# A change to a kernel

A Trainium2 kernel in Tile for eight cores. Each change is traced through the code before it is run; then its result is given, and at the end why.

## The inputs

From the reference program:

~~~python
D_MODEL = 1024
BATCH = 1
SEQ = 512
DEPTH = 1
CHUNK = 64
RET_HEADS = 8
RET_QK_DIM = 64
RET_V_DIM = 128
DSA_HEADS = 8
DSA_HEAD_DIM = 64
DSA_KV_LATENT = 128
IDX_HEADS = 8
IDX_DIM = 64
IDX_TOPK = 256
Q_BLOCK = 128
N_BUCKETS = 32
MAX_DISTANCE = 128
N_GROUPS = 4
EXPERTS_PER_GROUP = 4
N_EXPERTS = N_GROUPS * EXPERTS_PER_GROUP
EXPERT_FF = 256
EXPERT_TOPK = 2
MOE_BLOCK = 4096
ROPE_BASE = 10000.0
NORM_EPS = 1e-6
GN_EPS = 1e-5
IN_SPLITS = (RET_HEADS * RET_QK_DIM, RET_HEADS * RET_QK_DIM, RET_HEADS * RET_V_DIM, RET_HEADS * RET_V_DIM,
             DSA_HEADS * DSA_HEAD_DIM, DSA_KV_LATENT, IDX_HEADS * IDX_DIM, IDX_DIM, IDX_HEADS)
D_IN = sum(IN_SPLITS)
kernel_name = "chunk_causal_retention_dsa_hmoe_block"
_drawn_inputs = setup_float32
def setup_float32(seed: int = 0) -> dict:
    key = jax.random.key(0)
    ks = jax.random.split(key, 24)
    f = jnp.float32
    L, D = DEPTH, D_MODEL
    RV = RET_HEADS * RET_V_DIM
    DV = DSA_HEADS * DSA_HEAD_DIM
    def nrm(k, shape, scale):
        return jax.random.normal(k, shape, f) * scale
    def gain(k, shape):
        return 1.0 + 0.05 * jax.random.normal(k, shape, f)
    return {
        "x": nrm(ks[0], (BATCH, SEQ, D), 1.0),
        "c": nrm(ks[1], (BATCH, D), 1.0),
        "w_ada": nrm(ks[2], (L, D, 6 * D), 0.5 * D ** -0.5),
        "b_ada": nrm(ks[3], (L, 6 * D), 0.01),
        "norm_mix_g": gain(ks[4], (L, D)),
        "w_in": nrm(ks[5], (L, D, D_IN), D ** -0.5),
        "ret_gn_g": gain(ks[6], (L, RV)),
        "dsa_kv_norm_g": gain(ks[7], (L, DSA_KV_LATENT)),
        "w_dsa_kv_up": nrm(ks[8], (L, DSA_KV_LATENT, 2 * DSA_HEAD_DIM), DSA_KV_LATENT ** -0.5),
        "rel_bias": nrm(ks[9], (N_BUCKETS, DSA_HEADS), 0.5),
        "w_ret_out": nrm(ks[10], (L, RV, D), RV ** -0.5),
        "w_dsa_out": nrm(ks[11], (L, DV, D), DV ** -0.5),
        "w_gate": nrm(ks[12], (L, D, 2 * D), D ** -0.5),
        "b_gate": nrm(ks[13], (L, 2 * D), 0.01),
        "w_o": nrm(ks[14], (L, D, D), D ** -0.5),
        "norm_ffn_g": gain(ks[15], (L, D)),
        "w_group_router": nrm(ks[16], (L, D, N_GROUPS), D ** -0.5),
        "b_group_router": nrm(ks[17], (L, N_GROUPS), 0.01),
        "w_expert_router": nrm(ks[18], (L, D, N_EXPERTS), D ** -0.5),
        "b_expert_router": nrm(ks[19], (L, N_EXPERTS), 0.01),
        "w_exp_gate": nrm(ks[20], (L, N_EXPERTS, D, EXPERT_FF), D ** -0.5),
        "w_exp_up": nrm(ks[21], (L, N_EXPERTS, D, EXPERT_FF), D ** -0.5),
        "w_exp_down": nrm(ks[22], (L, N_EXPERTS, EXPERT_FF, D), EXPERT_FF ** -0.5),
        "norm_final_g": gain(ks[23], (D,)),
    }
def setup_float32(seed=0):
    import zlib
    import numpy as np
    out = dict(_drawn_inputs(seed))
    spreads = {}
    factors = {'b_ada': 4.94,
     'norm_mix_g': 3.725,
     'ret_gn_g': 8.0,
     'dsa_kv_norm_g': 8.0,
     'rel_bias': 4.734,
     'b_gate': 8.0,
     'norm_ffn_g': 3.402,
     'b_group_router': 8.0,
     'b_expert_router': 35.953}
    for name, (base, spread) in spreads.items():
        noise = np.random.default_rng([zlib.crc32(name.encode()), seed]).standard_normal(out[name].shape)
        drawn = base * np.exp(spread * noise) if base else spread * noise
        out[name] = __import__('jax').numpy.asarray(drawn.astype(out[name].dtype))
    for name, factor in factors.items():
        out[name] = (out[name] * factor).astype(out[name].dtype)
    return out
def setup_inputs():
    return {k: jnp.asarray(v).astype(jnp.bfloat16) for k, v in setup_float32(0).items()}
~~~

## The kernel

This version passes the check below. Parts that the changes do not touch are left out, as marked.

~~~python
import math
import ml_dtypes
import numpy as np
import concourse.bass as bass
from concourse import mybir
AF = mybir.ActivationFunctionType
ALU = mybir.AluOpType
AX = mybir.AxisListType
BF = mybir.dt.bfloat16
F16 = mybir.dt.float16
F32 = mybir.dt.float32
I16 = mybir.dt.int16
ALL = [list(range(8))]
RING = ("core_a", "core_b", "hbm")
NEG = -30000.0
NBIAS = 584
ROUNDS = 4
LEVELS = 5 ** ROUNDS
def input_shard_spec():
    return {
        "c": (None, RING),
        "w_ada": (None, RING, None),
        "w_gate": (None, None, RING),
        "b_gate": (None, RING),
        "ret_gn_g": (None, RING),
        "w_exp_gate": (None, RING, None, None),
        "w_exp_up": (None, RING, None, None),
        "w_exp_down": (None, RING, None, None),
    }
def _rel_bucket(rel):
    n = np.abs(rel)
    nf = np.maximum(n, 1).astype(np.float32)
    large = 8 + (np.log(nf / np.float32(8)) / np.float32(math.log(128 / 8)) * np.float32(8)).astype(np.int32)
    large = np.minimum(large, 15)
    return (rel > 0).astype(np.int32) * 16 + np.where(n < 8, n, large)
def _tables():
# ... lines 37 to 39 left out
    E = np.zeros((128, 4, 128))
# ... lines 41 to 74 left out
    cos, sin = np.tile(np.cos(ang), (2, 1)), np.tile(np.sin(ang), (2, 1))
# ... lines 76 to 84 left out
    t["iota"] = np.tile(np.arange(8), (128, 1))
# ... lines 86 to 102 left out
    for h in range(8):
        lg = np.log(1.0 - 2.0 ** (-5.0 - h))
# ... lines 105 to 107 left out
        cs[h, 64:, 0:512], cs[h, 64:, 512:1024] = cos * gk, sin * gk
        cs[h, :, 1152:] = np.exp(lg * 128 * np.arange(4))
    hot = np.zeros((8, 32, NBIAS))
    m = np.arange(NBIAS)
    for c in range(8):
        hot[c, _rel_bucket(m - 455 - 8 * c), m] = 1
    gsel = np.zeros((8, 16, 256))
    for c in range(8):
        for e in range(2):
            gsel[c, 2 * c + e, e * 128 : (e + 1) * 128] = 1
    bf = ml_dtypes.bfloat16
    return blob, cols, E.reshape(128, 512)[:64].astype(np.float32), idb, cs.astype(np.float16), hot.astype(bf), gsel.astype(np.float16), coef.astype(np.float32)
SHARE = dict(
    rl="C8", wa2="C8", w2="C8", ys="D8", wvgg="D8", wa1="G4", hfg="I4", wA="E20", wo="E20", wdo="B8",
    P="G4", hid="G4", sl="H4", PT="I4", hb="I4", sd="H4",
    hf="f2a", u32="f2a", mixa="f2a", hgf="f2b", xn="f2b", mixb="f2b", ht="f2b", u2f="f2c", junk="f2c", vf="f2c", vm="f2d", xoT="f2g", Ef="f2e", gb="f2e",
)
def kernel(tc, ins, outs):
    nc = tc.nc
    V, S, G, T, SP = nc.vector, nc.scalar, nc.gpsimd, nc.tensor, nc.sync
# ... lines 128 to 135 left out
    scr = nc.dram_tensor("bias_scr", [8, NBIAS], BF)
    x, out = ins["x"], outs[0]
    x2 = x.rearrange("b s d -> (b s) d")
    out2 = out.rearrange("b s d -> (b s) d")
# ... lines 140 to 142 left out
    with ExitStack() as es:
        sb = es.enter_context(tc.sbuf_pool(name="sb", bufs=1))
        pp = es.enter_context(tc.psum_pool(name="pp", bufs=4))
        def st(shape, dt, name):
            return sb.tile(shape, dt, name=name, tag=SHARE.get(name, name))
        def ps(shape, name, dt=F32, tag="ps"):
            return pp.tile(shape, dt, name=name, tag=tag)
        m1 = st([128, 16], F32, "m1"); m1g = st([128, 8, 16], F32, "m1g")
        m2 = st([128, 32], F32, "m2"); m2g = st([128, 8, 32], F32, "m2g")
        dq_s = st([128, 8, 64], F16, "dq_s"); dq_r = st([128, 8, 64], F16, "dq_r")
        ikx = st([128, 64], F32, "ikx"); ikg = st([128, 8, 64], F32, "ikg")
        lax = st([128, 64], F16, "lax"); lag = st([128, 8, 64], F16, "lag")
        uo = st([128, 2, 8, 64], F16, "uo"); uG = st([128, 8, 8, 64], F16, "uG")
        rt_s = st([128, 8, 64], F16, "rt_s"); rt_r = st([128, 8, 64], F16, "rt_r")
        gt_s = st([128, 8, 2, 64], F16, "gt_s"); gt_r = st([128, 8, 2, 64], F16, "gt_r")
        u2 = [st([128, 4, 64], BF, f"u2{i}") for i in range(2)]; ug = [st([128, 8, 4, 64], BF, f"ug{i}") for i in range(2)]
        gT = st([16, 64], F16, "gT"); gTg = st([16, 8, 64], F16, "gTg")
        PCS = ((0, 4), (4, 6), (6, 8))
        yr = [st([128, 8, b - a, 64], BF, f"yr{i}") for i, (a, b) in enumerate(PCS)]
        os_ = st([64, 1024], BF, "os_"); w13 = st([128, 2, 2, 8, 256], BF, "w13")
        og = w13[0:64].rearrange("p a b k f -> p (a b k f)").rearrange("p (r d) -> p r d", r=8)
        cc = es.enter_context(tc.collective(
            replica_groups=ALL,
            shared_outs=[t[:] for t in (m1g, m2g, ikg, lag, uG, rt_r, dq_r, gt_r, ug[0], ug[1], gTg, yr[0], yr[1], yr[2])] + [og],
            sems=16))
        sems = list(cc.sems)
        def gather(dst, src, i):
            inc = cc.remote_dma_broadcast_einops(dst, src, remote_sem=sems[i], repeat="R p f -> S p R f")
            cc.wait_inc(sems[i], inc, acquire=[dst])
        def a2a(dst, src, i):
            inc = cc.remote_dma_broadcast_einops(dst, src, remote_sem=sems[i], rearrange="R p S f -> S p R f")
            cc.wait_inc(sems[i], inc, acquire=[dst])
        def gate(ap):
            G.memset(ap, 0.0)
        es.enter_context(tc.manual_schedule())
        identb = st([128, 128], BF, "identb")
# ... lines 179 to 196 left out
        wdkv, wiq, wik, wiw = wA[:, :, 0:128], wA[:, :, 128:640], wA[:, :, 640:704], wA[:, :, 704:712]
        for k in range(8):
            SP.dma_start(wA[:, k], win[:, k, 3584:4296])
        Ef = st([64, 512], F32, "Ef")
# ... lines 201 to 203 left out
        SP.dma_start(blob[:, :nc2], blob_d[:, :nc2])
        def C(nm_):
            a, n = cols[nm_]
            return blob[:, a:a + n]
# ... lines 208 to 211 left out
        hot = st([32, NBIAS], BF, "hot")
# ... lines 213 to 231 left out
        V.memset(lo[:], 0.0)
        def heat(n):
            wps = ps([128, 256], "wps", tag="lg")
            for _ in range(n):
                T.matmul(wps[:], warm[:, 0:128], warm[:], start=True, stop=True)
# ... lines 237 to 251 left out
        junk = st([128, 1024], BF, "junk")
# ... lines 253 to 265 left out
        wikw = st([128, 8, 2, 64], BF, "wikw")
# ... lines 267 to 269 left out
        xoT = st([128, 8, 64], F32, "xoT")
        S.copy(xoT[:], xop[:])
        vT = st([128, 96], F32, "vT")
        V.tensor_copy(vT[:], vps[:])
        ident = st([128, 128], F16, "ident")
        S.copy(ident[:], identb[:])
        dg = st([64, 64], F32, "dg")
        V.tensor_scalar(dg[:], identf[0:64, 0:64], rstd[:], None, op0=ALU.mult)
        rb = ps([128, 64], "rb")
        T.matmul(rb[:], onesf[0:64, :], dg[:], start=True, stop=True)
        heat(11)
        mod1 = st([128, 2, 8], F32, "mod1")
        V.tensor_reduce(mod1[:].rearrange("p s k -> p (s k)"), m1g[:].rearrange("p r m -> p m r"), axis=AX.X, op=ALU.add)
        V.tensor_tensor(mod1[:].rearrange("p s k -> p (s k)"), mod1[:].rearrange("p s k -> p (s k)"), vT[:, 32:48], op=ALU.add)
        gs1 = st([128, 8], F32, "gs1")
        V.scalar_tensor_tensor(gs1[:], mod1[:, 1], 1.0, vT[:, 8:16], op0=ALU.add, op1=ALU.mult)
        xn = st([128, 8, 64], F32, "xn")
        u32 = st([128, 8, 64], F32, "u32")
        for a in range(2):
            ks = slice(4 * a, 4 * a + 4)
            V.tensor_tensor(xn[:, ks], xoT[:, ks], rb[:].unsqueeze(1).to_broadcast([128, 4, 64]), op=ALU.mult)
        for a in range(2):
            ks = slice(4 * a, 4 * a + 4)
            for k in range(4 * a, 4 * a + 4):
                V.tensor_scalar(u32[:, k], xn[:, k], gs1[:, k:k + 1], mod1[:, 0, k:k + 1], op0=ALU.mult, op1=ALU.add)
            S.copy(uo[:, 0, ks], u32[:, ks])
            if a:
                V.tensor_copy(wikw[:, 4:8], wik[:, 4:8].unsqueeze(2).to_broadcast([128, 4, 2, 64]))
            (V if a else G).tensor_tensor(uo[:, 1, ks], u32[:, ks], uo[:, 0, ks], op=ALU.subtract)
        ikp = ps([128, 64], "ikp")
        ikord = [(a, k) for a in range(2) for k in range(8)]
        for j, (a, k) in enumerate(ikord):
            T.matmul(ikp[:], wikw[:, k].rearrange("p a b -> p (a b)"), uo[:, a, k], start=(j == 0), stop=(j == 15))
        S.copy(ikx[:], ikp[:])
        gather(ikg[:], ikx[:], 1)
        gather(uG[:].rearrange("p r k q -> p r (k q)"), uo[:, 0].rearrange("p k q -> p (k q)"), 2)
        gate(blob[0:1, nc2:nc2 + 2])
        def loadw(dst, src, nk, wid):
            for k in range(nk):
                for c in range(0, wid, 512):
                    SP.dma_start(dst[:, k, c:c + 512], src[:, k, c:c + 512])
        ikf = ikg[:].rearrange("p c (j i) -> p j c i", j=8)
        iwp = ps([64, 8], "iwp")
        for a in range(2):
# ... lines 314 to 331 left out
        for a, b in ((0, 512), (512, NBIAS)):
            up = ps([8, b - a], f"up{a}", tag="lg")
            T.matmul(up[:], relb[:], hot[:, a:b], start=True, stop=True)
            ups.append(up)
        ubs = st([8, NBIAS], BF, "ubs")
        S.copy(ubs[:, 0:512], ups[0][:])
        S.copy(ubs[:, 512:], ups[1][:])
        wvgg = st([128, 8, 4, 128], BF, "wvgg")
        wvg = wvgg[:, :, 0:2]
        wg = wvgg[:, :, 2:4].rearrange("p k a b -> p k (a b)")
        SP.dma_start(blob[:, nc2:], blob_d[:, nc2:])
        for s in range(2):
            for k in range(0, 8, 2):
                SP.dma_start(wvg[:, k:k + 2, s], win[:, k:k + 2, 1024 + s * 1024:2048 + s * 1024].rearrange("p k (c d) -> p k c d", c=8)[:, :, bass.ds(pid, 1), :].rearrange("p k o d -> p k (o d)"))
            if not s:
                cs = st([128, 1156], F16, "cs")
                SP.dma_start(cs[:], cs_d[bass.ds(pid, 1)].rearrange("o p f -> p (o f)"))
                gam = st([128, 4], F32, "gam")
                SP.dma_start(scr[:, :], ubs[:])
        ush = st([128, 512], BF, "ush")
        sv = scr[:, :]
        for jj in range(2):
            SP.dma_start(ush[64 * jj:64 * jj + 64], bass.AP(tensor=sv.tensor, offset=64 * jj, ap=[[1, 8], [NBIAS, 8], [1, 512]]))
        for a, b in ((0, 2), (2, 4), (4, 6), (6, 8)):
            SP.dma_start(wg[:, a:b], ins["w_gate"].rearrange("l (k p) d -> p (l k) d", p=128)[:, a:b])
        wxm = st([128, 3, 8], F32, "wxm")
        V.tensor_tensor(wxm[:], wx[:, 1:4], C("hm").unsqueeze(1).to_broadcast([128, 3, 8]), op=ALU.mult)
        wcol = st([128, 3], F32, "wcol")
        V.tensor_reduce(wcol[:], wxm[:], axis=AX.X, op=ALU.add)
        for t in range(1, 4):
            V.tensor_scalar(wsel[:, t, t], C("hq").unsqueeze(1).to_broadcast([128, 2, 16]), wcol[:, t - 1:t], None, op0=ALU.mult)
        rl = st([128, 4, 512], F32, "rl")
        scp = ps([128, 512], "scp")
        def spm(t):
            W = 128 * (t + 1)
            sp_ = ps([128, W], f"sp{t}", tag="lg")
            T.matmul(sp_[:], iqbd[:, t].rearrange("p a b c -> p (a b c)"), ikf[:, 0:2 * (t + 1)], start=True, stop=True)
            if t % 2:
                S.activation(rl[:, t, :W], sp_[:], AF.Relu)
            else:
                V.tensor_scalar(rl[:, t, :W], sp_[:], 0.0, None, op0=ALU.max)
        def scm(t):
            W = 128 * (t + 1)
            T.matmul(scp[:, :W], wsel[:, t].rearrange("p a b c -> p (a b c)"), rl[:, t, :W], start=(t == 3), stop=(t == 1))
# ... lines 376 to 397 left out
        vf = st([128, 512], F32, "vf")
# ... lines 399 to 425 left out
        vm = st([128, 512], F32, "vm")
# ... lines 427 to 433 left out
        msk = st([128, 512], F16, "msk")
        V.tensor_scalar(msk[:], vf[:], th[:], NEG, op0=ALU.is_lt, op1=ALU.mult)
        E = C("Em")
        def uk(k):
            return uG[:, :, k]
        bgh = st([128, 2], F32, "bgh")
# ... lines 440 to 478 left out
        wo = st([128, 8, 1024], BF, "wo")
# ... lines 480 to 484 left out
        dvp = ps([128, 4, 128], "dvp")
# ... lines 486 to 491 left out
        for a in range(2):
            rp = ps([64, 512], f"rp{a}")
            T.matmul(rp[:], rsm[:, 2 * a], qc[:], start=True, stop=False)
            T.matmul(rp[:], rsm[:, 2 * a + 1], qs[:], start=False, stop=True)
            q_ = st([64, 512], F16, f"qkT{a}")
            S.copy(q_[:], rp[:])
            qkT.append(q_)
        rvp = ps([128, 4, 128], "rvp", tag="lg")
        for t in range(4):
            T.matmul(rvp[:, t], rvT[:, t * 128:(t + 1) * 128], C("cen"), start=True, stop=True)
        rv = st([128, 4, 4, 128], F16, "rv")
        S.copy(rv[:, 0], rvp[:])
        for par in range(2):
            pr = slice(par * 64, par * 64 + 64)
            S.copy(dqbd[pr, :, par], dq_r[pr].rearrange("p (m a) (t q) -> p a t m q", a=2, t=4)[:, par])
        gp_ = ps([128, 512], "gp_", tag="lg")
        for k in range(2):
            T.matmul(gp_[:], wvg[:, k, 1], uk(k), start=(k == 0), stop=False)
        sd = st([128, 4, 512], F16, "sd")
        for t in range(4):
            W = 512 - 128 * t
            rsp = ps([128, W], f"rsp{t}")
            T.matmul(rsp[:], qkT[1][:, t * 128:(t + 1) * 128], qkT[0][:, t * 128:], start=True, stop=True)
            S.copy(sd[:, t, :W], rsp[:])
            G.tensor_tensor(sd[:, t, 0:128], sd[:, t, 0:128], cs[:, 1024:1152], op=ALU.mult)
        for n in (2, 3):
            G.tensor_scalar(rv[:, n, 0:4 - n], rv[:, 0, 0:4 - n], gam[:, n:n + 1], None, op0=ALU.mult)
        S.activation(rv[:, 1, 0:3], rvp[:, 0:3], AF.Copy, scale=gam[:, 1:2])
        for k in range(2, 8):
            T.matmul(gp_[:], wvg[:, k, 1], uk(k), start=False, stop=(k == 7))
        v2 = st([128, 4, 128], F16, "v2")
        S.copy(v2[:], dvp[:])
        gth = st([128, 512], F16, "gth"); gf = st([128, 512], F16, "gf")
        S.activation(gth[:], gp_[:], AF.Tanh, scale=0.5)
        S.activation(gf[:], gp_[:], AF.Copy, scale=gnh[:])
        lgs = []
        for t in range(4):
            W = 128 * (t + 1)
            lg = ps([128, W], f"lg{t}", tag="lg")
            T.matmul(lg[:], dqbd[:, t].rearrange("p a b c -> p (a b c)"), dkT[:, :W], start=True, stop=False)
            T.matmul(lg[:], C("perm"), ush[:, 384 - 128 * t:384 - 128 * t + W], start=False, stop=False)
            if t == 0:
                T.matmul(lg[:], E[:, 0:128], C("neg0"), start=False, stop=True)
            lgs.append(lg)
        for t in (3, 2, 1):
            T.matmul(lgs[t][:], E[:, t * 128:(t + 1) * 128], msk[:, :128 * (t + 1)], start=False, stop=True)
        rop = ps([128, 4, 128], "rop")
        for m in range(4):
            for t in range(m + 1):
# ... lines 541 to 545 left out
        G.tensor_tensor(rmu[:, 1], rmu[:, 0], mhalf[:, 0:4], op=ALU.pow)
        gg0 = ps([128, 8, 64], "gg0")
        for k in range(8):
            T.matmul(gg0[:], wg[:, k, 0:128], uk(k), start=(k == 0), stop=(k == 7))
        gg1 = ps([128, 8, 64], "gg1")
        for k in range(3):
            T.matmul(gg1[:], wg[:, k, 128:256], uk(k), start=(k == 0), stop=False)
        P = st([128, 4, 512], F16, "P")
        nm = st([128, 4], F32, "nm"); sm = st([128, 4], F32, "sm"); ri = st([128, 4], F32, "ri")
        dgr = st([128, 4, 128], F16, "dgr")
        PT = st([128, 4, 4, 128], F16, "PT")
        rdg = st([128, 4, 128], F16, "rdg")
        onp = ps([128, 512], "onp")
        order = (3, 2, 1, 0)
        def rden(t):
            V.reciprocal(ri[:, t:t + 1], sm[:, t:t + 1])
            V.tensor_scalar(dgr[:, t], ident[:], ri[:, t:t + 1], None, op0=ALU.mult)
        for t in order:
            W = 128 * (t + 1)
# ... lines 565 to 568 left out
        on = st([128, 4, 128], F16, "on")
        S.copy(on[:], rop[:])
        op_ = ps([128, 4, 2, 4, 16], "op_")
        def trp(t):
            ptp = ps([128, t + 1, 128], f"ptp{t}", tag="lg")
            for k in range(t + 1):
                T.matmul(ptp[:, k], P[:, t, k * 128:(k + 1) * 128], dgr[:, t], start=True, stop=True)
            (S.copy if t in (3, 1) else V.tensor_copy)(PT[:, t, 0:t + 1], ptp[:])
        def pv(t):
            for k in range(t + 1):
                T.matmul(op_[:, t].rearrange("p a b c -> p (a b c)"), v2[:, k], PT[:, t, k], start=(k == 0), stop=(k == t))
        for t in order:
            rden(t)
        trp(3)
        trp(2)
        for m in range(4):
            V.tensor_scalar(rdg[:, m], ident[:], rmu[:, 1, m:m + 1], None, op0=ALU.mult)
        for k in range(3, 8):
            T.matmul(gg1[:], wg[:, k, 128:256], uk(k), start=False, stop=(k == 7))
        trp(1)
        trp(0)
        for m in range(4):
            T.matmul(onp[:, m * 128:(m + 1) * 128], on[:, m], rdg[:, m], start=True, stop=True)
        V.tensor_tensor(rt_s[:].rearrange("p c (j i) -> p j c i", j=8), onp[:].rearrange("p (j c i) -> p j c i", j=8, c=8),
                        sg[:].rearrange("p (c j i) -> p j c i", j=8, c=8), op=ALU.mult)
        a2a(rt_r[:], rt_s[:], 4)
        S.activation(gt_s[:, :, 0], gg0[:], AF.Tanh, bias=bgh[:, 0:1], scale=0.5)
        S.activation(gt_s[:, :, 1], gg1[:], AF.Tanh, bias=bgh[:, 1:2], scale=0.5)
        a2a(gt_r[:].rearrange("p r m q -> p r (m q)"), gt_s[:].rearrange("p r m q -> p r (m q)"), 5)
        for t in order:
            pv(t)
        mps2 = ps([128, 32, 2], "mps2")
        for m in range(32):
            T.matmul(mps2[:, m], wa2[:, m * 128:(m + 1) * 128], scT[:], start=True, stop=True)
        odT = st([128, 4, 4, 16], F16, "odT")
        for par in range(2):
            pr = slice(par * 64, par * 64 + 64)
            S.copy(odT[pr].rearrange("p m t q -> p t m q"), op_[pr, :, par])
        m2t = st([128, 32, 2], F32, "m2t")
        S.copy(m2t[:], mps2[:])
        G.tensor_tensor(m2[:], m2t[:, :, 0], m2t[:, :, 1], op=ALU.add)
        gather(m2g[:], m2[:], 6)
        ydp = ps([128, 8, 64], "ydp")
        for d in range(8):
            for k in range(4):
                T.matmul(ydp[:, d], wdo[:, k, d * 128:(d + 1) * 128], odT[:, k].rearrange("p a b -> p (a b)"), start=(k == 0), stop=(k == 3))
        yrp = ps([128, 8, 64], "yrp")
# ... lines 616 to 618 left out
        SP.dma_start(wrt[:, :, 0:4], ins["w_group_router"].rearrange("l (k p) d -> p (l k) d", p=128))
        SP.dma_start(wrt[:, :, 4:20], ins["w_expert_router"].rearrange("l (k p) d -> p (l k) d", p=128))
        brt = st([1, 20], BF, "brt")
        SP.dma_start(brt[:, 0:4], ins["b_group_router"][:, :])
        SP.dma_start(brt[:, 4:20], ins["b_expert_router"][:, :])
        gsel = st([16, 256], F16, "gsel")
        SP.dma_start(gsel[:], gsel_d[bass.ds(pid, 1)].rearrange("o b m -> b (o m)"))
        w1, w3 = w13[:, 0], w13[:, 1]
        gfin = st([64, 1024], BF, "gfin")
        gfa = ins["norm_final_g"][:]
        w2 = st([128, 2, 2, 1024], BF, "w2")
        for e in range(2):
            for a, b in ((0, 2), (2, 4), (4, 6), (6, 8)):
                SP.dma_start(w1[:, e, a:b], ins["w_exp_gate"][0, e].rearrange("(k p) f -> p k f", p=128)[:, a:b])
            for a, b in ((0, 2), (2, 4), (4, 6), (6, 8)):
                SP.dma_start(w3[:, e, a:b], ins["w_exp_up"][0, e].rearrange("(k p) f -> p k f", p=128)[:, a:b])
        for e in range(2):
            for f in range(2):
                for a in (0, 512):
                    SP.dma_start(w2[:, e, f, a:a + 512], ins["w_exp_down"][0, e, f * 128:(f + 1) * 128, a:a + 512])
        SP.dma_start(gfin[:], bass.AP(tensor=gfa.tensor, offset=0, ap=[[0, 64], [1, 1024]]))
        gv = gt_r[:].rearrange("p r m q -> p (r m) q")
        mixa = st([128, 8, 64], F32, "mixa")
        mixb = st([128, 8, 64], F32, "mixb")
        mix = st([128, 8, 64], F16, "mix")
        V.scalar_tensor_tensor(mixb[:], gv[:, 8:16], 1.0, ydp[:], op0=ALU.add, op1=ALU.mult)
        mod2 = st([128, 4, 8], F32, "mod2")
        m2f = mod2[:].rearrange("p s k -> p (s k)")
        V.tensor_reduce(m2f, m2g[:].rearrange("p r m -> p m r"), axis=AX.X, op=ALU.add)
        V.tensor_tensor(m2f, m2f, vT[:, 48:80], op=ALU.add)
        g1h = st([128, 8], F32, "g1h")
        V.tensor_scalar(g1h[:], mod2[:, 0], 0.5, None, op0=ALU.mult)
        gs2 = st([128, 8], F32, "gs2")
        V.scalar_tensor_tensor(gs2[:], mod2[:, 2], 1.0, vT[:, 16:24], op0=ALU.add, op1=ALU.mult)
        for a in range(2):
            ks = slice(4 * a, 4 * a + 4)
            V.scalar_tensor_tensor(mixa[:, ks], gv[:, ks], 1.0, yrp[:, ks], op0=ALU.add, op1=ALU.mult)
            V.tensor_tensor(mix[:, ks], mixa[:, ks], mixb[:, ks], op=ALU.add)
        aop = ps([128, 8, 64], "aop")
        for a in range(2):
            for d in range(8):
                for k in range(4 * a, 4 * a + 4):
                    T.matmul(aop[:, d], wo[:, k, d * 128:(d + 1) * 128], mix[:, k], start=(d == 0 and k == 0), stop=(d == 7 and k == 7))
        heat(8)
        h = st([128, 8, 64], F32, "h")
        sq = st([128, 8, 64], BF, "sq")
        hg = st([128, 8, 64], F32, "hg")
        sp2 = ps([64, 1], "ssp2")
        for a in range(2):
            ks = slice(4 * a, 4 * a + 4)
            for k in range(4 * a, 4 * a + 4):
                V.scalar_tensor_tensor(h[:, k], aop[:, k], g1h[:, k:k + 1], xoT[:, k], op0=ALU.mult, op1=ALU.add)
            S.activation(sq[:, ks], h[:, ks], AF.Square)
            for k in range(4 * a, 4 * a + 4):
                T.matmul(sp2[:], sq[:, k], C("ones")[:, 0:1], start=(k == 0), stop=(k == 7))
        V.tensor_tensor(hg[:], h[:], gs2[:].unsqueeze(2).to_broadcast([128, 8, 64]), op=ALU.mult)
        heat(7)
        mse = st([64, 2], F32, "mse")
        S.activation(mse[:, 0:1], sp2[:], AF.Copy, bias=1e-6, scale=1.0 / 1024)
        G.tensor_tensor(mse[:, 1:2], mse[:, 0:1], mhalf[0:64, 0:1], op=ALU.pow)
        dgx = st([64, 64], F32, "dgx")
        V.tensor_scalar(dgx[:], identf[0:64, 0:64], mse[:, 1:2], None, op0=ALU.mult)
        rbx = ps([128, 64], "rbx")
        T.matmul(rbx[:], onesf[0:64, :], dgx[:], start=True, stop=True)
        u2f = st([128, 8, 64], F32, "u2f")
        for a in range(2):
            ks = slice(4 * a, 4 * a + 4)
            V.tensor_tensor(hg[:, ks], hg[:, ks], rbx[:].unsqueeze(1).to_broadcast([128, 4, 64]), op=ALU.mult)
            V.tensor_tensor(u2[a][:], hg[:, ks], mod2[:, 1, ks].unsqueeze(2).to_broadcast([128, 4, 64]), op=ALU.add)
            gather(ug[a][:].rearrange("p r k q -> p r (k q)"), u2[a][:].rearrange("p k q -> p (k q)"), 7 + 5 * a)
        V.tensor_tensor(u2f[:], hg[:], mod2[:, 1].unsqueeze(2).to_broadcast([128, 8, 64]), op=ALU.add)
        g2d = st([128, 8, 128], F16, "g2d")
        h16 = st([128, 8, 64], F16, "h16")
        heat(14)
        wrf = st([128, 8, 20], F32, "wrf")
        G.tensor_copy(wrf[:], wrt[:])
# ... lines 695 to 697 left out
        hps = [ps([64, (b - a) * 128], f"hps{i}") for i, (a, b) in enumerate(PCS)]
        hid = st([128, 4, 512], BF, "hid")
        gb = st([128, 2, 512], BF, "gb")
        sl = st([128, 4, 512], BF, "sl")
        hb = st([128, 4, 512], BF, "hb")
        gts = st([64, 16], F16, "gts")
        def router():
            rp_ = ps([64, 20], "rp_")
            for k in range(8):
                T.matmul(rp_[:], u2f[:, k], wrf[:, k], start=(k == 0), stop=False)
            T.matmul(rp_[:], onesf[0:1, 0:64], brf[:], start=False, stop=True)
            gl = st([64, 20], F32, "gl")
            V.tensor_copy(gl[:], rp_[:])
            gmx = st([64, 1], F32, "gmx")
            V.tensor_reduce(gmx[:], gl[:, 0:4], axis=AX.X, op=ALU.max, negate=True)
            ge = st([64, 4], F32, "ge"); gse = st([64, 1], F32, "gse"); gpr = st([64, 1], F32, "gpr")
            S.activation(ge[:], gl[:, 0:4], AF.Exp, bias=gmx[:], accum_out=gse[:])
            gm = st([64, 4], F32, "gm")
            V.tensor_scalar(gm[:], gl[:, 0:4], gmx[:], 0.0, op0=ALU.add, op1=ALU.is_lt)
            el = st([64, 4, 4], F32, "el")
            V.scalar_tensor_tensor(el[:], gm[:].unsqueeze(2).to_broadcast([64, 4, 4]), -1e30, gl[:, 4:20].rearrange("p (a b) -> p a b", a=4), op0=ALU.mult, op1=ALU.add)
            t8 = st([64, 8], F32, "t8")
            V.max(t8[:], el[:].rearrange("p a b -> p (a b)"))
            nv1 = st([64, 1], F32, "nv1")
            V.tensor_scalar(nv1[:], t8[:, 0:1], -1.0, None, op0=ALU.mult)
            ee = st([64, 16], F32, "ee")
            S.activation(ee[:], el[:].rearrange("p a b -> p (a b)"), AF.Exp, bias=nv1[:])
            ew = st([64, 16], F32, "ew"); es1 = st([64, 1], F32, "es1")
            V.scalar_tensor_tensor(ew[:], el[:].rearrange("p a b -> p (a b)"), t8[:, 1:2], ee[:], op0=ALU.is_ge, op1=ALU.mult, accum_out=es1[:])
            V.tensor_tensor(gpr[:], es1[:], gse[:], op=ALU.mult)
            V.reciprocal(gpr[:], gpr[:])
            V.tensor_scalar(gts[:], ew[:], gpr[:], None, op0=ALU.mult)
        pabs = {}
        def mm(i, w, ks):
            e, f = i // 2, i % 2
            if 0 in ks:
                pabs[i, w] = ps([128, 512], f"p{w}{i}", tag="lg")
            for k in ks:
                T.matmul(pabs[i, w][:], (w1, w3)[w][:, e, k, f * 128:(f + 1) * 128], ug[k // 4][:, :, k % 4], start=(k == 0), stop=(k == 7))
        for ks in (range(0, 4), range(4, 8)):
            for i in range(2):
                for w in range(2):
                    mm(i, w, ks)
                    if ks[0] == 0 and i == 0 and w == 1:
                        router()
                    if ks[0] == 0 and i == 1 and w == 1:
                        gtp = ps([16, 64], "gtp", F16)
                        T.transpose(gtp[:], gts[:], ident[0:64, 0:64])
                        V.tensor_copy(gT[:], gtp[:])
                        gather(gTg[:], gT[:], 8)
        for k in range(8):
            G.tensor_scalar(g2d[:, k], ident[:], mod2[:, 3, k:k + 1], None, op0=ALU.mult)
        for i in range(4):
            e = i // 2
            if i >= 2:
                for w in range(2):
                    mm(i, w, range(8))
            S.activation(sl[:, i], pabs[i, 0][:], AF.Silu)
            V.tensor_tensor(hb[:, i], pabs[i, 1][:], sl[:, i], op=ALU.mult)
            if i == 1:
                for e2 in range(2):
                    gbp = ps([128, 512], f"gbp{e2}")
                    T.matmul(gbp[:], gsel[:, e2 * 128:(e2 + 1) * 128], gTg[:].rearrange("p r q -> p (r q)"), start=True, stop=True)
                    S.copy(gb[:, e2], gbp[:])
                V.tensor_tensor(hid[:, 0], hb[:, 0], gb[:, 0], op=ALU.mult)
            if i >= 1:
                V.tensor_tensor(hid[:, i], hb[:, i], gb[:, e], op=ALU.mult)
        for i, (a, b) in enumerate(PCS):
            for k in range(a, b):
                T.matmul(hps[i][:, (k - a) * 128:(k - a + 1) * 128], h16[:, k], ident[:], start=(k == a), stop=False)
        yst = st([128, 4096], BF, "ys")
        for i, (a, b) in enumerate(PCS):
            yv = yst[:, 512 * a:512 * b].rearrange("p (r k q) -> p r k q", r=8, q=64)
            for d in range(a, b):
                yp = ps([128, 8, 64], f"yp{d}", tag="lg")
                for f in range(4):
                    T.matmul(yp[:].rearrange("p a b -> p (a b)"), w2[:, f // 2, f % 2, d * 128:(d + 1) * 128], hid[:, f], start=(f == 0), stop=(f == 3))
                if d == 7:
                    S.copy(yv[:, 0:4, d - a], yp[:, 0:4])
                    V.tensor_copy(yv[:, 4:8, d - a], yp[:, 4:8])
                else:
                    (V.tensor_copy if d % 2 else S.copy)(yv[:, :, d - a], yp[:])
            a2a(yr[i][:].rearrange("p r k q -> p r (k q)"), yst[:, 512 * a:512 * b].rearrange("p (r f) -> p r f", r=8), (9, 10, 11)[i])
        hfg = st([64, 1024], F32, "hfg")
# ... lines 782 to 802 left out
~~~

## The check

Each version is built for the chip and then run in the instruction-level simulator with its race detector on. The run must end, and the outputs must be finite and agree with the reference within bounds. A version can fail by a data race, a semaphore race, a deadlock, NaN or inf, wrong values, a read of memory that it has not written, or a refusal by the build. The simulator fills memory that was never written with NaN and refuses most reads of bytes that still belong to an earlier tile. Tile gives a tile its slot at its first write; tiles of one tag take their slots in the order in which the code first writes them, while other ready work may be reordered; a deadlock over slots is found when the kernel is built.

## Change 1, to the kernel above

~~~diff
--- before.py
+++ after.py
@@ -120,7 +120,7 @@
 SHARE = dict(
     rl="C8", wa2="C8", w2="C8", ys="D8", wvgg="D8", wa1="G4", hfg="I4", wA="E20", wo="E20", wdo="B8",
     P="G4", hid="G4", sl="H4", PT="I4", hb="I4", sd="H4",
-    hf="f2a", u32="f2a", mixa="f2a", hgf="f2b", xn="f2b", mixb="f2b", ht="f2b", u2f="f2c", junk="f2c", vf="f2c", vm="f2d", xoT="f2g", Ef="f2e", gb="f2e",
+    hf="f2a", u32="f2a", mixa="f2a", hgf="f2b", xn="f2b", mixb="f2b", t1="f2a", t2x="f2b", hot="hg", u2f="f2c", junk="f2c", vf="f2c", vm="f2d", xoT="f2g", Ef="f2e", gb="f2e",
 )
 def kernel(tc, ins, outs):
     nc = tc.nc
@@ -155,6 +155,7 @@
         uo = st([128, 2, 8, 64], F16, "uo"); uG = st([128, 8, 8, 64], F16, "uG")
         rt_s = st([128, 8, 64], F16, "rt_s"); rt_r = st([128, 8, 64], F16, "rt_r")
         gt_s = st([128, 8, 2, 64], F16, "gt_s"); gt_r = st([128, 8, 2, 64], F16, "gt_r")
+        rbs = st([128, 64], F32, "rbs"); rbg = st([128, 8, 64], F32, "rbg")
         u2 = [st([128, 4, 64], BF, f"u2{i}") for i in range(2)]; ug = [st([128, 8, 4, 64], BF, f"ug{i}") for i in range(2)]
         gT = st([16, 64], F16, "gT"); gTg = st([16, 8, 64], F16, "gTg")
         PCS = ((0, 4), (4, 6), (6, 8))
@@ -163,8 +164,8 @@
         og = w13[0:64].rearrange("p a b k f -> p (a b k f)").rearrange("p (r d) -> p r d", r=8)
         cc = es.enter_context(tc.collective(
             replica_groups=ALL,
-            shared_outs=[t[:] for t in (m1g, m2g, ikg, lag, uG, rt_r, dq_r, gt_r, ug[0], ug[1], gTg, yr[0], yr[1], yr[2])] + [og],
-            sems=16))
+            shared_outs=[t[:] for t in (m1g, m2g, ikg, lag, uG, rt_r, dq_r, gt_r, ug[0], ug[1], rbg, gTg, yr[0], yr[1], yr[2])] + [og],
+            sems=17))
         sems = list(cc.sems)
         def gather(dst, src, i):
             inc = cc.remote_dma_broadcast_einops(dst, src, remote_sem=sems[i], repeat="R p f -> S p R f")
@@ -285,17 +286,24 @@
         V.scalar_tensor_tensor(gs1[:], mod1[:, 1], 1.0, vT[:, 8:16], op0=ALU.add, op1=ALU.mult)
         xn = st([128, 8, 64], F32, "xn")
         u32 = st([128, 8, 64], F32, "u32")
-        for a in range(2):
+        for a in (1, 0):
             ks = slice(4 * a, 4 * a + 4)
             V.tensor_tensor(xn[:, ks], xoT[:, ks], rb[:].unsqueeze(1).to_broadcast([128, 4, 64]), op=ALU.mult)
-        for a in range(2):
-            ks = slice(4 * a, 4 * a + 4)
-            for k in range(4 * a, 4 * a + 4):
-                V.tensor_scalar(u32[:, k], xn[:, k], gs1[:, k:k + 1], mod1[:, 0, k:k + 1], op0=ALU.mult, op1=ALU.add)
+        def modu(eng, ks, n):
+            eng.tensor_tensor(u32[:, ks], xn[:, ks], gs1[:, ks].unsqueeze(2).to_broadcast([128, n, 64]), op=ALU.mult)
+            eng.tensor_tensor(u32[:, ks], u32[:, ks], mod1[:, 0, ks].unsqueeze(2).to_broadcast([128, n, 64]), op=ALU.add)
+        def lohalf(eng, ks):
+            eng.tensor_tensor(uo[:, 1, ks], u32[:, ks], uo[:, 0, ks], op=ALU.subtract)
+        ka, kb, kc = slice(0, 4), slice(4, 6), slice(6, 8)
+        modu(G, kc, 2)
+        modu(V, ka, 4)
+        modu(V, kb, 2)
+        V.tensor_copy(wikw[:, 4:8], wik[:, 4:8].unsqueeze(2).to_broadcast([128, 4, 2, 64]))
+        for ks in (kc, ka, kb):
             S.copy(uo[:, 0, ks], u32[:, ks])
-            if a:
-                V.tensor_copy(wikw[:, 4:8], wik[:, 4:8].unsqueeze(2).to_broadcast([128, 4, 2, 64]))
-            (V if a else G).tensor_tensor(uo[:, 1, ks], u32[:, ks], uo[:, 0, ks], op=ALU.subtract)
+        lohalf(G, kc)
+        lohalf(V, ka)
+        lohalf(V, kb)
         ikp = ps([128, 64], "ikp")
         ikord = [(a, k) for a in range(2) for k in range(8)]
         for j, (a, k) in enumerate(ikord):
@@ -348,12 +356,12 @@
                 SP.dma_start(cs[:], cs_d[bass.ds(pid, 1)].rearrange("o p f -> p (o f)"))
                 gam = st([128, 4], F32, "gam")
                 SP.dma_start(scr[:, :], ubs[:])
+        for a, b in ((0, 2), (2, 4), (4, 6), (6, 8)):
+            SP.dma_start(wg[:, a:b], ins["w_gate"].rearrange("l (k p) d -> p (l k) d", p=128)[:, a:b])
         ush = st([128, 512], BF, "ush")
         sv = scr[:, :]
         for jj in range(2):
             SP.dma_start(ush[64 * jj:64 * jj + 64], bass.AP(tensor=sv.tensor, offset=64 * jj, ap=[[1, 8], [NBIAS, 8], [1, 512]]))
-        for a, b in ((0, 2), (2, 4), (4, 6), (6, 8)):
-            SP.dma_start(wg[:, a:b], ins["w_gate"].rearrange("l (k p) d -> p (l k) d", p=128)[:, a:b])
         wxm = st([128, 3, 8], F32, "wxm")
         V.tensor_tensor(wxm[:], wx[:, 1:4], C("hm").unsqueeze(1).to_broadcast([128, 3, 8]), op=ALU.mult)
         wcol = st([128, 3], F32, "wcol")
@@ -505,7 +513,7 @@
             pr = slice(par * 64, par * 64 + 64)
             S.copy(dqbd[pr, :, par], dq_r[pr].rearrange("p (m a) (t q) -> p a t m q", a=2, t=4)[:, par])
         gp_ = ps([128, 512], "gp_", tag="lg")
-        for k in range(2):
+        for k in range(4):
             T.matmul(gp_[:], wvg[:, k, 1], uk(k), start=(k == 0), stop=False)
         sd = st([128, 4, 512], F16, "sd")
         for t in range(4):
@@ -514,27 +522,29 @@
             T.matmul(rsp[:], qkT[1][:, t * 128:(t + 1) * 128], qkT[0][:, t * 128:], start=True, stop=True)
             S.copy(sd[:, t, :W], rsp[:])
             G.tensor_tensor(sd[:, t, 0:128], sd[:, t, 0:128], cs[:, 1024:1152], op=ALU.mult)
+            if t == 2:
+                for k in range(4, 8):
+                    T.matmul(gp_[:], wvg[:, k, 1], uk(k), start=False, stop=(k == 7))
         for n in (2, 3):
             G.tensor_scalar(rv[:, n, 0:4 - n], rv[:, 0, 0:4 - n], gam[:, n:n + 1], None, op0=ALU.mult)
         S.activation(rv[:, 1, 0:3], rvp[:, 0:3], AF.Copy, scale=gam[:, 1:2])
-        for k in range(2, 8):
-            T.matmul(gp_[:], wvg[:, k, 1], uk(k), start=False, stop=(k == 7))
-        v2 = st([128, 4, 128], F16, "v2")
-        S.copy(v2[:], dvp[:])
         gth = st([128, 512], F16, "gth"); gf = st([128, 512], F16, "gf")
         S.activation(gth[:], gp_[:], AF.Tanh, scale=0.5)
         S.activation(gf[:], gp_[:], AF.Copy, scale=gnh[:])
-        lgs = []
-        for t in range(4):
+        v2 = st([128, 4, 128], F16, "v2")
+        S.copy(v2[:], dvp[:])
+        lgs = {}
+        for t in (3, 2, 1, 0):
             W = 128 * (t + 1)
             lg = ps([128, W], f"lg{t}", tag="lg")
             T.matmul(lg[:], dqbd[:, t].rearrange("p a b c -> p (a b c)"), dkT[:, :W], start=True, stop=False)
             T.matmul(lg[:], C("perm"), ush[:, 384 - 128 * t:384 - 128 * t + W], start=False, stop=False)
             if t == 0:
                 T.matmul(lg[:], E[:, 0:128], C("neg0"), start=False, stop=True)
-            lgs.append(lg)
-        for t in (3, 2, 1):
-            T.matmul(lgs[t][:], E[:, t * 128:(t + 1) * 128], msk[:, :128 * (t + 1)], start=False, stop=True)
+            lgs[t] = lg
+            if t == 1:
+                for t2_ in (3, 2, 1):
+                    T.matmul(lgs[t2_][:], E[:, t2_ * 128:(t2_ + 1) * 128], msk[:, :128 * (t2_ + 1)], start=False, stop=True)
         rop = ps([128, 4, 128], "rop")
         for m in range(4):
             for t in range(m + 1):
@@ -580,6 +590,7 @@
         for t in order:
             rden(t)
         trp(3)
+        S.activation(gt_s[:, :, 0], gg0[:], AF.Tanh, bias=bgh[:, 0:1], scale=0.5)
         trp(2)
         for m in range(4):
             V.tensor_scalar(rdg[:, m], ident[:], rmu[:, 1, m:m + 1], None, op0=ALU.mult)
@@ -592,7 +603,6 @@
         V.tensor_tensor(rt_s[:].rearrange("p c (j i) -> p j c i", j=8), onp[:].rearrange("p (j c i) -> p j c i", j=8, c=8),
                         sg[:].rearrange("p (c j i) -> p j c i", j=8, c=8), op=ALU.mult)
         a2a(rt_r[:], rt_s[:], 4)
-        S.activation(gt_s[:, :, 0], gg0[:], AF.Tanh, bias=bgh[:, 0:1], scale=0.5)
         S.activation(gt_s[:, :, 1], gg1[:], AF.Tanh, bias=bgh[:, 1:2], scale=0.5)
         a2a(gt_r[:].rearrange("p r m q -> p r (m q)"), gt_s[:].rearrange("p r m q -> p r (m q)"), 5)
         for t in order:
@@ -632,16 +642,20 @@
                 SP.dma_start(w1[:, e, a:b], ins["w_exp_gate"][0, e].rearrange("(k p) f -> p k f", p=128)[:, a:b])
             for a, b in ((0, 2), (2, 4), (4, 6), (6, 8)):
                 SP.dma_start(w3[:, e, a:b], ins["w_exp_up"][0, e].rearrange("(k p) f -> p k f", p=128)[:, a:b])
-        for e in range(2):
-            for f in range(2):
-                for a in (0, 512):
-                    SP.dma_start(w2[:, e, f, a:a + 512], ins["w_exp_down"][0, e, f * 128:(f + 1) * 128, a:a + 512])
-        SP.dma_start(gfin[:], bass.AP(tensor=gfa.tensor, offset=0, ap=[[0, 64], [1, 1024]]))
         gv = gt_r[:].rearrange("p r m q -> p (r m) q")
         mixa = st([128, 8, 64], F32, "mixa")
         mixb = st([128, 8, 64], F32, "mixb")
         mix = st([128, 8, 64], F16, "mix")
         V.scalar_tensor_tensor(mixb[:], gv[:, 8:16], 1.0, ydp[:], op0=ALU.add, op1=ALU.mult)
+        for a in range(2):
+            ks = slice(4 * a, 4 * a + 4)
+            V.scalar_tensor_tensor(mixa[:, ks], gv[:, ks], 1.0, yrp[:, ks], op0=ALU.add, op1=ALU.mult)
+            V.tensor_tensor(mix[:, ks], mixa[:, ks], mixb[:, ks], op=ALU.add)
+        aop = [ps([128, 4, 64], f"aop{i}") for i in range(2)]
+        for a in range(2):
+            for d in range(8):
+                for k in range(4 * a, 4 * a + 4):
+                    T.matmul(aop[d // 4][:, d % 4], wo[:, k, d * 128:(d + 1) * 128], mix[:, k], start=(d % 4 == 0 and k == 0), stop=(d % 4 == 3 and k == 7))
         mod2 = st([128, 4, 8], F32, "mod2")
         m2f = mod2[:].rearrange("p s k -> p (s k)")
         V.tensor_reduce(m2f, m2g[:].rearrange("p r m -> p m r"), axis=AX.X, op=ALU.add)
@@ -650,16 +664,14 @@
         V.tensor_scalar(g1h[:], mod2[:, 0], 0.5, None, op0=ALU.mult)
         gs2 = st([128, 8], F32, "gs2")
         V.scalar_tensor_tensor(gs2[:], mod2[:, 2], 1.0, vT[:, 16:24], op0=ALU.add, op1=ALU.mult)
-        for a in range(2):
-            ks = slice(4 * a, 4 * a + 4)
-            V.scalar_tensor_tensor(mixa[:, ks], gv[:, ks], 1.0, yrp[:, ks], op0=ALU.add, op1=ALU.mult)
-            V.tensor_tensor(mix[:, ks], mixa[:, ks], mixb[:, ks], op=ALU.add)
-        aop = ps([128, 8, 64], "aop")
-        for a in range(2):
-            for d in range(8):
-                for k in range(4 * a, 4 * a + 4):
-                    T.matmul(aop[:, d], wo[:, k, d * 128:(d + 1) * 128], mix[:, k], start=(d == 0 and k == 0), stop=(d == 7 and k == 7))
-        heat(8)
+        shf = st([128, 8], F16, "shf")
+        V.tensor_copy(shf[:], mod2[:, 1])
+        cpp = ps([128, 8, 64], "cpp")
+        cst = st([128, 8], F32, "cst")
+        def cterm(e):
+            for i in range(4 * e, 4 * e + 4):
+                for k in range(8):
+                    T.matmul(cpp[:, i], (w1, w3)[i % 2][:, e, k, (i // 2 % 2) * 128:(i // 2 % 2 + 1) * 128], shf[:, k:k + 1].to_broadcast([128, 64]), start=(k == 0), stop=(k == 7))
         h = st([128, 8, 64], F32, "h")
         sq = st([128, 8, 64], BF, "sq")
         hg = st([128, 8, 64], F32, "hg")
@@ -667,12 +679,23 @@
         for a in range(2):
             ks = slice(4 * a, 4 * a + 4)
             for k in range(4 * a, 4 * a + 4):
-                V.scalar_tensor_tensor(h[:, k], aop[:, k], g1h[:, k:k + 1], xoT[:, k], op0=ALU.mult, op1=ALU.add)
+                V.scalar_tensor_tensor(h[:, k], aop[a][:, k - 4 * a], g1h[:, k:k + 1], xoT[:, k], op0=ALU.mult, op1=ALU.add)
             S.activation(sq[:, ks], h[:, ks], AF.Square)
+            V.tensor_tensor(u2[a][:], h[:, ks], gs2[:, ks].unsqueeze(2).to_broadcast([128, 4, 64]), op=ALU.mult)
+            gather(ug[a][:].rearrange("p r k q -> p r (k q)"), u2[a][:].rearrange("p k q -> p (k q)"), 7 + 5 * a)
+            if not a:
+                cterm(0)
             for k in range(4 * a, 4 * a + 4):
                 T.matmul(sp2[:], sq[:, k], C("ones")[:, 0:1], start=(k == 0), stop=(k == 7))
+        gate(w2[0:1, 0, 0, 0:2])
+        for e in range(2):
+            for f in range(2):
+                for a in (0, 512):
+                    SP.dma_start(w2[:, e, f, a:a + 512], ins["w_exp_down"][0, e, f * 128:(f + 1) * 128, a:a + 512])
+        SP.dma_start(gfin[:], bass.AP(tensor=gfa.tensor, offset=0, ap=[[0, 64], [1, 1024]]))
+        cterm(1)
+        S.copy(cst[:], cpp[:, :, 0])
         V.tensor_tensor(hg[:], h[:], gs2[:].unsqueeze(2).to_broadcast([128, 8, 64]), op=ALU.mult)
-        heat(7)
         mse = st([64, 2], F32, "mse")
         S.activation(mse[:, 0:1], sp2[:], AF.Copy, bias=1e-6, scale=1.0 / 1024)
         G.tensor_tensor(mse[:, 1:2], mse[:, 0:1], mhalf[0:64, 0:1], op=ALU.pow)
@@ -680,12 +703,11 @@
         V.tensor_scalar(dgx[:], identf[0:64, 0:64], mse[:, 1:2], None, op0=ALU.mult)
         rbx = ps([128, 64], "rbx")
         T.matmul(rbx[:], onesf[0:64, :], dgx[:], start=True, stop=True)
+        S.copy(rbs[:], rbx[:])
+        gather(rbg[:], rbs[:], 16)
+        rbf = rbg[:].rearrange("p r q -> p (r q)")
         u2f = st([128, 8, 64], F32, "u2f")
-        for a in range(2):
-            ks = slice(4 * a, 4 * a + 4)
-            V.tensor_tensor(hg[:, ks], hg[:, ks], rbx[:].unsqueeze(1).to_broadcast([128, 4, 64]), op=ALU.mult)
-            V.tensor_tensor(u2[a][:], hg[:, ks], mod2[:, 1, ks].unsqueeze(2).to_broadcast([128, 4, 64]), op=ALU.add)
-            gather(ug[a][:].rearrange("p r k q -> p r (k q)"), u2[a][:].rearrange("p k q -> p (k q)"), 7 + 5 * a)
+        V.tensor_tensor(hg[:], hg[:], rbx[:].unsqueeze(1).to_broadcast([128, 8, 64]), op=ALU.mult)
         V.tensor_tensor(u2f[:], hg[:], mod2[:, 1].unsqueeze(2).to_broadcast([128, 8, 64]), op=ALU.add)
         g2d = st([128, 8, 128], F16, "g2d")
         h16 = st([128, 8, 64], F16, "h16")
@@ -734,34 +756,38 @@
                 pabs[i, w] = ps([128, 512], f"p{w}{i}", tag="lg")
             for k in ks:
                 T.matmul(pabs[i, w][:], (w1, w3)[w][:, e, k, f * 128:(f + 1) * 128], ug[k // 4][:, :, k % 4], start=(k == 0), stop=(k == 7))
+        t1 = st([128, 512], F32, "t1"); t2x = st([128, 512], F32, "t2x")
+        for k in range(8):
+            G.tensor_scalar(g2d[:, k], ident[:], mod2[:, 3, k:k + 1], None, op0=ALU.mult)
         for ks in (range(0, 4), range(4, 8)):
             for i in range(2):
                 for w in range(2):
                     mm(i, w, ks)
-                    if ks[0] == 0 and i == 0 and w == 1:
-                        router()
-                    if ks[0] == 0 and i == 1 and w == 1:
-                        gtp = ps([16, 64], "gtp", F16)
-                        T.transpose(gtp[:], gts[:], ident[0:64, 0:64])
-                        V.tensor_copy(gT[:], gtp[:])
-                        gather(gTg[:], gT[:], 8)
-        for k in range(8):
-            G.tensor_scalar(g2d[:, k], ident[:], mod2[:, 3, k:k + 1], None, op0=ALU.mult)
+            if ks[0] == 0:
+                router()
         for i in range(4):
             e = i // 2
             if i >= 2:
                 for w in range(2):
                     mm(i, w, range(8))
-            S.activation(sl[:, i], pabs[i, 0][:], AF.Silu)
-            V.tensor_tensor(hb[:, i], pabs[i, 1][:], sl[:, i], op=ALU.mult)
-            if i == 1:
+            V.tensor_tensor(t1[:], pabs[i, 0][:], rbf, op=ALU.mult)
+            S.activation(sl[:, i], t1[:], AF.Silu, bias=cst[:, 2 * i:2 * i + 1])
+            V.tensor_tensor(t2x[:], pabs[i, 1][:], rbf, op=ALU.mult)
+            V.scalar_tensor_tensor(hb[:, i], t2x[:], cst[:, 2 * i + 1:2 * i + 2], sl[:, i], op0=ALU.add, op1=ALU.mult)
+            if i == 0:
+                gtp = ps([16, 64], "gtp", F16)
+                T.transpose(gtp[:], gts[:], ident[0:64, 0:64])
+                V.tensor_copy(gT[:], gtp[:])
+                gather(gTg[:], gT[:], 8)
+            if i == 2:
                 for e2 in range(2):
                     gbp = ps([128, 512], f"gbp{e2}")
                     T.matmul(gbp[:], gsel[:, e2 * 128:(e2 + 1) * 128], gTg[:].rearrange("p r q -> p (r q)"), start=True, stop=True)
                     S.copy(gb[:, e2], gbp[:])
-                V.tensor_tensor(hid[:, 0], hb[:, 0], gb[:, 0], op=ALU.mult)
-            if i >= 1:
-                V.tensor_tensor(hid[:, i], hb[:, i], gb[:, e], op=ALU.mult)
+                for j in range(2):
+                    V.tensor_tensor(hid[:, j], hb[:, j], gb[:, 0], op=ALU.mult)
+            if i >= 2:
+                V.tensor_tensor(hid[:, i], hb[:, i], gb[:, 1], op=ALU.mult)
         for i, (a, b) in enumerate(PCS):
             for k in range(a, b):
                 T.matmul(hps[i][:, (k - a) * 128:(k - a + 1) * 128], h16[:, k], ident[:], start=(k == a), stop=False)
~~~

### Trace

1. Hunks in order.
 - SHARE: `t1` joins f2a, `t2x` joins f2b, `hot` joins the tag "hg".
 - New tiles `rbs`, `rbg`; `rbg` enters `shared_outs`; `sems=17`.
 - Modulation: split over `kc`, `ka`, `kb` on G and V, writing `u32`, `uo`.
 - `wg` DMAs go ahead of the `ush` DMAs.
 - `gp_` matmuls regrouped as 0-3 and 4-7; `v2` copy later; `lgs` becomes a dict filled 3,2,1,0.
 - First `gt_s` Tanh goes after `trp(3)`.
 - `w2`/`gfin` DMAs later, behind `gate(w2...)`; `mix` and `aop` earlier; `aop` becomes two tiles.
 - New `shf`, `cpp`, `cst`, `cterm`; `u2` sent without rstd and shift; `heat(8)` and `heat(7)` removed.
 - `rbx` copied to `rbs` and gathered on semaphore 16.
 - Expert loop: `t1`, `t2x`, `cst`; router, transpose and `gbp` at new places; `hid` at i=2 and 3.

2. Space. Added per partition: `rbs` 256 B, `rbg` 2048 B, `shf` 16 B, `cst` 32 B before padding. `hot` of 584 x 2 = 1168 B moves into the 2048 B slot of `hg`. `t1` and `t2x` are 512 x 4 = 2048 B, the size of `u32` and `xn`. Net growth is a little over 1 KiB; the full total cannot be formed from the printed code.

3. Do the shared tags deadlock? `hot` is last read by `T.matmul(up[:], relb[:], hot[:, a:b]...)`, far ahead of the first write of `hg`. In f2a the printed order is `u32`, `mixa`, `t1`. `mixa` is last read when `mix` is formed, before `t1`. In f2b, `mixb` likewise ends before `t2x`. `hf`, `hgf`, `ht` are written in no printed line, so their place is not read here. Among the printed tiles no one waits on a later one.

4. Modulation. Do the slices cover k = 0..7? `ka` is 0-3, `kb` 4-5, `kc` 6-7. Each gets `xn*gs1`, then `+mod1[:,0]`, the old two-operation formula. G touches `xn`, `gs1`, `mod1`, `u32`, `uo`, all SBUF; the PSUM operand `rb` is read only by V. GpSimd's read after write of `u32` stays within each core's partitions, and Tile adds the waits. `wikw[:, 4:8]` is still written before the `ikp` matmuls. All sixteen (a,k) operands have a writer.

5. `scr` to `ush`. Four more weight DMAs now sit between `SP.dma_start(scr[:, :], ubs[:])` and the reads of `scr`. The Trainium skill's DMA page says that one queue does not order a read after an earlier write; the completion semaphore does. That wait belongs to the tracked DRAM tensor pair, whose relative order is unchanged; the four DMAs write `wg`, which neither touches.

6. PSUM tag "lg", four slots, through attention. `rvp` and `gp_` hold two. `lg3` and `lg2` take the other two, `lg1` needs one of the first two released, `lg0` the other. The readers of `rvp` are `S.copy(rv[:, 0], rvp[:])` and the `rv[:, 1, 0:3]` activation; those of `gp_` are `gth` and `gf`. All four precede `lg3` in the code and none needs a logits tile. `gp_` itself is finished inside the `t == 2` trip, before `rsp3`, so `gth` has its data. Mask matmuls for 3, 2, 1 come at the t=1 trip, when all three dict keys exist; t=0 closes its own group with `neg0`. Each group has its own bank, so no start clears another's bits.

7. "ps" tag there. `dvp` is held until the later `v2` copy. With `rp0` and `rp1` copied to `qkT` first, the `rsp` tiles rotate through the other three slots, each freed by `S.copy(sd...)`. `rop` can take a freed `rsp` slot. Scalar's order is sd copies, `rv`, `gth`, `gf`, `v2`; no member waits for a later matmul. The moved Tanh reads `gg0`, whose k=7 stop is already issued; `a2a(gt_r...)` still follows both halves.

8. `aop` split. Trip a=0, d=0, k=0 starts bank 0; d=1, k=0 has start False on cleared bits and overwrites; d=4, k=0 starts the second bank. At a=1, k=4..7 accumulate, with stops at d=3 and d=7, k=7. The PSUM page allows one start per bank with later columns overwriting cleared bits, which is this pattern. The read index `aop[a][:, k - 4 * a]` is d%4 for k=d: k=5 gives `aop[1][:, 1]`.

9. "ps" slots from there. Order of first writes: `ydp`, `yrp`, `aop0`, `aop1`, `cpp`, `sp2`, `rbx`. `cterm(0)` runs before the first `sp2` matmul, so `cpp` takes a slot freed by `ydp` or `yrp`, `sp2` the other. `rbx` takes that of `aop0`, last read by `h` at a=0. Afterwards `rp_`, `gtp`, `gbp0`, `gbp1` and three `hps` each find earlier readers emitted ahead of them.

10. `cterm`. Index i = 4e+2f+w: `(w1, w3)[i % 2]`, f = `i // 2 % 2`. For i=6: e=1, f=1, w1. The expert loop reads `cst[:, 2*i]` with i=2e+f, and i=3 gives 6, gate weights of e=1, f=1. They agree. Could a start for column group i+1 spoil group i? It clears bits, not data, and group i has ended with k=7. Operands are bf16 stationary and F16 moving, the mix already seen in `wo` with `mix`. `S.copy(cst[:], cpp[:, :, 0])` follows `cterm(1)`.

11. Algebra. Former input was (h*gs2)*rstd + shift. By linearity W^T of it is rstd*(W^T(h*gs2)) + W^T shift. The new `t1 = pabs*rbf`, then Silu with bias `cst`; `(t2x + cst) * sl` matches. Columns of `pabs` are (r q) from `ug[...][:, :, k % 4]`, and `rbf` is `rbg` flattened as (r q). `rbs` holds rstd for the 64 tokens in every partition, since `onesf` spreads the diagonal. `u2f` keeps rstd and shift for the router.

12. Semaphore 16. Of the printed waits none uses it; 17 entries make index 16 legal, and `gather` has the form of `gather(ikg[:], ikx[:], 1)`. `acquire=[dst]` stands between arrival and `rbf`'s first read. `rbg` has a tag of its own, so a peer's write meets no local tile.

13. `gate(w2...)`: GpSimd memsets two bf16 elements in SBUF as the first write of `w2` in C8, waiting for `wa2`'s last matmul, long issued. The DMA over the same bytes is a tracked write after write. `w2` is first read at `yp`, after the DMAs.

14. Expert loop. Lower halves give `p00`, `p10`, `p01`, `p11`: four slots. Router V work is issued before `t1`, and its matmuls come between the halves, so T does not wait on V in a circle. At i=2, `mm(2, ...)` takes slots read by `t1` and `t2x` at i=0; i=3 takes those of i=1. `t1` at i=1 waits for Silu at i=0, which waits for `t1` and `cst`. `gtp` at i=0 follows `gts`; `gTg` is read at i=2. `hid[:, 0:2]` use `gb[:, 0]`, `hid[:, 2]` and `hid[:, 3]` use `gb[:, 1]`: every hid block has one writer before `yp`.

15. `og` aliases `w13`, and `cterm` adds reads of it. Does a peer's final output overtake them? `cst` feeds `hb`, then `hid`, `yst` and the a2a this core sends, so the added reads finish before its last contribution leaves. The final send itself is in lines left out.

16. Weighing. No printed fault survives. The riskiest new access is `rbf` read from a remotely written `rbg`, closed by `cc.wait_inc(sems[i], inc, acquire=[dst])` with i=16. What remains is any hidden users of f2a and f2b and the unformed space total. The forecast is a pass.

Verdict before the run: it passes the check (chance of passing: 83 in 100).

### Result

The version passed the check.

## Why change 1 passed

A near version deadlocked:

~~~text
concourse.bass_interp.DeadlockException: Deadlock detected!
Tile vm_567 (needed by I-568, InstTensorScalarPtr from kernel.py::435) is waiting for a slot of tag 'f2d' of pool 'sb' (bufs=1); all of that tag's slots are held by rbg_117.
If the tiles on a line above must be live at the same time, raise bufs= for their tag or give some of them another tag.
Core 0, ins I-569, InstStreamShuffle from kernel.py::436 deadlocked waiting for instruction I-568, InstTensorScalarPtr from kernel.py::435 to start in instruction I-569
Core 0, ins I-570, InstMax from kernel.py::437 deadlocked waiting for instruction I-568, InstTensorScalarPtr from kernel.py::435 to complete in instruction I-570
[cut]
~~~

From that version to this one:

~~~diff
--- before.py
+++ after.py
@@ -121,5 +121,5 @@
     rl="C8", wa2="C8", w2="C8", ys="D8", wvgg="D8", wa1="G4", hfg="I4", wA="E20", wo="E20", wdo="B8",
     P="G4", hid="G4", sl="H4", PT="I4", hb="I4", sd="H4",
-    hf="f2a", u32="f2a", mixa="f2a", hgf="f2b", xn="f2b", mixb="f2b", t1="f2a", t2x="f2b", rbg="f2d", u2f="f2c", junk="f2c", vf="f2c", vm="f2d", xoT="f2g", Ef="f2e", gb="f2e",
+    hf="f2a", u32="f2a", mixa="f2a", hgf="f2b", xn="f2b", mixb="f2b", t1="f2a", t2x="f2b", hot="hg", u2f="f2c", junk="f2c", vf="f2c", vm="f2d", xoT="f2g", Ef="f2e", gb="f2e",
 )
 def kernel(tc, ins, outs):
~~~

The risky point is the slot of `rbg`. It is listed in `shared_outs` when the collective opens, before any of the attention work, and its last readers are the multiplications by `rbf` in the expert loop. A slot taken when the collective opens is then held across the whole middle of the kernel.

The near version put it in a shared tag, `rbg="f2d"`, with `vm="f2d"`. The pool is `bufs=1`. The message names the pair: `vm_567` waits for a slot of tag 'f2d', "held by rbg_117". `vm` is needed in the selection part, long before `rbg` is last read, so the slot could not be freed first. That `shared_outs` is what takes the slot so early is likely; the message shows only that it was held.

In this version `rbg` is absent from `SHARE`, so `SHARE.get(name, name)` gives it a tag of its own and `vm` has `f2d` to itself among the printed names. `rbg` then costs 8 x 64 x 4 = 2048 B per partition. `hot="hg"` gives back 584 x 2 = 1168 B, and is safe because `hot` ends at `T.matmul(up[:], relb[:], hot[:, a:b]...)`, well before `hg` is written.

The deciding rule, one live tile per slot, comes from the message and the `bufs=1` in the code.

The trace in hindsight. The forecast was right. Step 12 decided it: "`rbg` has a tag of its own", though it was argued from peer writes and not from the wait of `vm`, the conflict the near version shows. Step 3 added the matching check that `hot` ends before `hg`. Step 1 misses that the change also drops `ht="f2b"` from `SHARE`, and step 3 still names `ht` beside f2b's tiles, though a tile of that name would now have a tag of its own, and no printed line writes one. Recounted: 256 + 2048 + 16 + 32 - 1168 = 1184 B, as step 2's "a little over 1 KiB" says, provided no left-out line writes an `ht`, which would add its own slot.

Step 15 rested on left-out lines, for the final send; for `hf` and `hgf` step 3 had no printed line. The pass settles the space total and those tags for the build, and shows no race reported in the final send. It settles nothing about the chip.

To carry over. When a change adds a tile to a collective's `shared_outs`, give it a tag that no tile used between the collective's opening and the shared tile's last read shares in a pool with `bufs=1`; a tag whose local users look finished by the time of the gather is not enough.
